# A change to a kernel

A Trainium2 kernel in Tile for eight cores. Each change is traced through the code before it is run; then its result is given, and at the end why.

## The inputs

From the reference program:

~~~python
D_MODEL = 1024
BATCH = 1
SEQ = 1024
DEPTH = 1
HEAD_DIM = 64
N_ATTN_HEADS = 16
D_ATTN = N_ATTN_HEADS * HEAD_DIM
N_RWKV_HEADS = D_MODEL // HEAD_DIM
D_RWKV = N_RWKV_HEADS * HEAD_DIM
ROPE_DIM = HEAD_DIM // 4
ROPE_THETA = 500000.0
DILATED_GROUPS = ((128, 1), (512, 4), (2048, 16))
BLOCK = 128
DECAY_LORA = 64
ICLR_LORA = 64
GATE_LORA = 128
D_FF = -(-8 * D_MODEL // (3 * 256)) * 256
RMS_EPS = 1e-6
GN_EPS = 64e-5
N_BRANCHES = 2
D_SHIFTED = 3 * D_RWKV + DECAY_LORA + ICLR_LORA + GATE_LORA
D_IN_PROJ = 3 * D_ATTN + D_SHIFTED + N_BRANCHES * D_MODEL
kernel_name = "hybrid_dilated_attn_rwkv7_block"
_drawn_inputs = setup_float32
def setup_float32(seed: int = 0) -> dict:
    key = jax.random.key(0)
    ks = jax.random.split(key, 22)
    f32 = jnp.float32
    L = DEPTH
    def nrm(k, shape, scale):
        return jax.random.normal(k, shape, f32) * scale
    return {
        "x": nrm(ks[0], (BATCH, SEQ, D_MODEL), 1.0),
        "norm_mix_g": 1.0 + nrm(ks[1], (L, D_MODEL), 0.02),
        "w_in": nrm(ks[2], (L, D_MODEL, D_IN_PROJ), D_MODEL ** -0.5),
        "shift_mu": jax.random.uniform(ks[3], (L, D_SHIFTED), f32),
        "decay_w0": jax.random.uniform(ks[4], (L, D_RWKV), f32, -6.0, 1.0),
        "decay_w2": nrm(ks[5], (L, DECAY_LORA, D_RWKV), 0.1 * DECAY_LORA ** -0.5),
        "iclr_a0": nrm(ks[6], (L, D_RWKV), 0.1),
        "iclr_a2": nrm(ks[7], (L, ICLR_LORA, D_RWKV), 0.1 * ICLR_LORA ** -0.5),
        "gate_g2": nrm(ks[8], (L, GATE_LORA, D_RWKV), GATE_LORA ** -0.5),
        "k_k": 0.85 + nrm(ks[9], (L, D_RWKV), 0.02),
        "k_a": 1.0 + nrm(ks[10], (L, D_RWKV), 0.02),
        "r_k": nrm(ks[11], (L, N_RWKV_HEADS, HEAD_DIM), 0.1),
        "ln_x_w": 1.0 + nrm(ks[12], (L, D_RWKV), 0.02),
        "ln_x_b": nrm(ks[13], (L, D_RWKV), 0.02),
        "proj_attn": nrm(ks[14], (L, D_ATTN, D_MODEL), D_ATTN ** -0.5),
        "proj_rwkv": nrm(ks[15], (L, D_RWKV, D_MODEL), D_RWKV ** -0.5),
        "w_out": nrm(ks[16], (L, D_MODEL, D_MODEL), D_MODEL ** -0.5),
        "norm_ffn_g": 1.0 + nrm(ks[17], (L, D_MODEL), 0.02),
        "ffn_w_gate": nrm(ks[18], (L, D_MODEL, D_FF), D_MODEL ** -0.5),
        "ffn_w_up": nrm(ks[19], (L, D_MODEL, D_FF), D_MODEL ** -0.5),
        "ffn_w_down": nrm(ks[20], (L, D_FF, D_MODEL), D_FF ** -0.5),
        "norm_final_g": 1.0 + nrm(ks[21], (D_MODEL,), 0.02),
    }
def setup_float32(seed=0):
    import zlib
    import numpy as np
    out = dict(_drawn_inputs(seed))
    spreads = {}
    factors = {'norm_mix_g': 4.18,
     'decay_w2': 64.0,
     'iclr_a0': 4.132,
     'iclr_a2': 4.331,
     'k_k': 200.0,
     'k_a': 8.0,
     'ln_x_w': 200.0,
     'ln_x_b': 200.0,
     'norm_ffn_g': 31.512,
     'norm_final_g': 20.729}
    for name, (base, spread) in spreads.items():
        noise = np.random.default_rng([zlib.crc32(name.encode()), seed]).standard_normal(out[name].shape)
        drawn = base * np.exp(spread * noise) if base else spread * noise
        out[name] = __import__('jax').numpy.asarray(drawn.astype(out[name].dtype))
    for name, factor in factors.items():
        out[name] = (out[name] * factor).astype(out[name].dtype)
    return out
def setup_inputs():
    return {k: jnp.asarray(v).astype(jnp.bfloat16) for k, v in setup_float32(0).items()}
~~~

## The kernel

This version passes the check below. Parts that the changes do not touch are left out, as marked.

~~~python
from collections import deque
from contextlib import ExitStack
import ml_dtypes
import numpy as np
import concourse.bass as bass
from concourse import mybir
from concourse.kernels.custom_comms.mesh import (
    tile_mesh_allgather_device,
    tile_mesh_alltoall_device,
)
F32 = mybir.dt.float32
BF = mybir.dt.bfloat16
OP = mybir.AluOpType
AF = mybir.ActivationFunctionType
AX = mybir.AxisListType
EIGHT = ("core_a", "core_b", "hbm")
GROUPS = [list(range(8))]
DECAY = float(np.exp(-0.5))
BIG = -1.0e30
T = 1024
NFF = 22
def input_shard_spec():
    row = (None, EIGHT)
    return {
        "x": (None, EIGHT, None),
        "decay_w2": (None, None, EIGHT),
        "iclr_a2": (None, None, EIGHT),
        "gate_g2": (None, None, EIGHT),
        "decay_w0": row,
        "iclr_a0": row,
        "k_k": row,
        "k_a": row,
        "ln_x_w": row,
        "ln_x_b": row,
        "r_k": (None, EIGHT, None),
    }
def _count(d):
    return (
        ((d >= 0) & (d <= 128)).astype(np.float32)
        + ((d >= 0) & (d <= 512) & (d % 4 == 0))
        + ((d >= 0) & (d % 16 == 0))
    )
# ... lines 43 to 47 left out
    stack_i = (pl[:, None] == i64[None]).astype(np.float32)
    stack_c = stack_i - 1.0 / 64
# ... lines 50 to 76 left out
    col = np.arange(T)
# ... lines 78 to 83 left out
def kernel(tc, ins, outs):
    nc = tc.nc
    pe, dve, act, pool, sp = nc.tensor, nc.vector, nc.scalar, nc.gpsimd, nc.sync
# ... lines 87 to 93 left out
    cp = stack.enter_context(tc.sbuf_pool(name="cst", bufs=1))
    tp = stack.enter_context(tc.sbuf_pool(name="tmp", bufs=2))
# ... lines 96 to 100 left out
    BANKS = {"r0": 2, "r1": 2, "f": 2, "a": 2}
    def order_after(later, earlier):
        tc.add_manual_dep(
            later.ins,
            earlier.ins.name,
            mybir.DependencyInfo(mybir.DependencyClass.NoSync, mybir.DependencyReason.DATA),
            reason="activation table order",
        )
    HF = range(2)
    sw = [prep.tile([128, 512], F32, name=f"sw{i}") for i in HF]
    S = [prep.tile([128, 512], F32, name=f"S{i}") for i in HF]
    hm = [prep.tile([128, 4, 128], BF, name=f"hm{i}") for i in HF]
    def bank(tag, name):
        return pp.tile([128, 512], F32, name=name, tag=tag, bufs=BANKS[tag])
    def cv(ap):
        return ap.rearrange("p (c t) -> p c t", t=64)
    def tv(ap):
        return ap.rearrange("p (a b) -> p a b", b=128)
    def flat(ap):
        return ap.rearrange("p a b -> p (a b)")
    def bc(ap, shape):
        return ap.to_broadcast(shape)
    x_own = cp.tile([128, T], BF, name="x_own")
    sp.dma_start(out=x_own[:], in_=ins["x"][0])
    rowsA = cp.tile([8, 128], BF, name="rowsA")
    sp.dma_start(out=rowsA[:], in_=ins["norm_mix_g"][0].rearrange("(a b) -> a b", b=128))
    cs = cp.tile([128, csmall.shape[1]], BF, name="cs")
    sp.dma_start(out=cs[:], in_=csmall_d[:, :])
    w_in = ins["w_in"][0].rearrange("(k p) c -> p k c", p=128)
    wl = prep.tile([128, 8, 256], BF, name="wl", tag="w4")
    sp.dma_start(out=wl[:], in_=w_in[:, :, 6144:6400])
    def gate(dst, src):
        dve.tensor_copy(dst, src)
    def load_cols(name, off, n=128, after=None):
        w = prep.tile([128, 8, n], BF, name=name, tag=f"w{n // 64}", bufs=(4 if n == 128 else 1))
        if after is not None:
            gate(w[0:1, 0, 0:1], after)
        sp.dma_start(out=w[:], in_=w_in[:, :, bass.ds(pid * n + off, n)])
        return w
    rows = cp.tile([32, 128], BF, name="rows")
# ... lines 141 to 144 left out
    )
    def row(q, i, n, ap):
        q.dma_start(out=rows[i : i + n, :], in_=ap)
    row(act, 19, 2, ins["shift_mu"][0, 3072:3328].rearrange("(a b) -> a b", b=128))
# ... lines 149 to 158 left out
    w2p = cp.tile([128, 128], BF, name="w2p")
    a2p = cp.tile([128, 128], BF, name="a2p")
    g2 = cp.tile([128, 128], BF, name="g2")
    dve.memset(w2p[64:128, :], 0.0)
    dve.memset(a2p[0:64, :], 0.0)
    sp.dma_start(out=w2p[0:64, :], in_=ins["decay_w2"][0])
    sp.dma_start(out=a2p[64:128, :], in_=ins["iclr_a2"][0])
    sp.dma_start(out=g2[:], in_=ins["gate_g2"][0])
    off = 0
    def take(n):
        nonlocal off
        v = cs[:, off : off + n]
        off += n
        return v
    ident = take(128)
    stack_i, stack_c, m_strict, m_incl, m1t = (take(64) for _ in range(5))
# ... lines 175 to 178 left out
    mhalf = cp.tile([128, 1], F32, name="mhalf")
    pool.memset(mhalf[:], -0.5)
    last_square, last_pow = [], []
    def rstd_of(halves, name):
        ss = []
        for i, src in enumerate(halves):
            junk = tp.tile([128, T // len(halves)], BF, name=f"{name}_j{i}", tag="junk", bufs=1)
            s_ = cp.tile([128, 1], F32, name=f"{name}_ss{i}")
            last_square[:] = [act.activation(junk[:], src, AF.Square, accum_out=s_[:])]
            ss.append(s_)
        ms = cp.tile([128, 1], F32, name=name + "_ms")
        dve.tensor_scalar(ms[:], ss[0][:], 1.0 / T, 1e-6, OP.mult, OP.add)
        for s_ in ss[1:]:
            m2 = cp.tile([128, 1], F32, name=name + "_ms2")
            dve.scalar_tensor_tensor(m2[:], s_[:], 1.0 / T, ms[:], OP.mult, OP.add)
            ms = m2
        rs = cp.tile([128, 1], F32, name=name + "_rs")
        last_pow[:] = [pool.tensor_tensor(rs[:], ms[:], mhalf[:, 0:1], OP.pow)]
        return rs
    def norm_T(halves, rs, gcols, dst, name):
        for hf in range(2):
            h = tp.tile([128, 512], BF, name=f"{name}_h{hf}", tag="t1", bufs=4)
            dve.tensor_scalar(h[:], halves[hf], rs[:, 0:1], None, OP.mult)
            ps = bank(f"r{hf}", f"{name}_p{hf}")
            for k in range(4):
                pe.matmul(
                    ps[:, 128 * k : 128 * k + 128], lhsT=h[:, 128 * k : 128 * k + 128], rhs=ident, start=True, stop=True
                )
            dve.tensor_tensor(dst[hf], tv(ps[:]), bc(gcols(hf).unsqueeze(2), [128, 4, 128]), OP.mult)
# ... lines 208 to 212 left out
    gmix = cp.tile([128, 8], F32, name="gmix")
    dve.tensor_copy(gmix[:], vga[:, 0:8])
    hT = [prep.tile([128, 8, 4, 128], BF, name=f"hT{i}") for i in range(2)]
    def two(p, name, shape=(128, 512), dt=BF, tag=None, bufs=None):
        kw = {} if tag is None else {"tag": tag, "bufs": bufs}
        return [p.tile(list(shape), dt, name=f"{name}{hf}", **kw) for hf in HF]
    zeroed = []
    def new_bd(name, eng):
        ts = two(core, name, (128, 8, 128))
        for t_ in ts:
            for ap in (t_[0:64, :, 64:128], t_[64:128, :, 0:64]):
                z = eng.memset(ap, 0.0)
                if eng is pool:
                    zeroed.append(z)
        return ts
    def c3(name, p=core):
        return two(p, name, (128, 8, 64))
    vps = bank("f", "vps")
    pe.matmul(vps[:, 0:32], lhsT=rows[:], rhs=ident[0:32, 0:32], start=True, stop=True)
    vec = cp.tile([128, 32], F32, name="vec")
    dve.tensor_copy(vec[:], vps[:, 0:32])
    omu = cp.tile([128, 5], F32, name="omu")
    dve.tensor_scalar(omu[:], vec[:, 16:21], -1.0, 1.0, OP.mult, OP.add)
    nkk = cp.tile([128, 2], F32, name="nkk")
    dve.tensor_scalar(nkk[:, 0:1], vec[:, 23:24], -1.0, None, OP.mult)
    dve.tensor_scalar(nkk[:, 1:2], vec[:, 24:25], -1.0, 1.0, OP.mult, OP.add)
    cbias = cp.tile([128, 2], F32, name="cbias")
    dve.memset(cbias[:, 0:1], 20.0 * float(np.log(2.0)))
    dve.memset(cbias[:, 1:2], 64e-5)
    def col(i):
        return vec[:, i : i + 1]
    norm_T(xh, rs1, lambda hf: gmix[:, 4 * hf : 4 * hf + 4], [t[:] for t in hm], "n1")
    bdb, bda, bdA, bdT0 = (new_bd(n, dve) for n in ("bdb", "bda", "bdA", "bdT0"))
    bdk, bdv, bdAk, bdP, bdVc = (new_bd(n, pool) for n in ("bdk", "bdv", "bdAk", "bdP", "bdVc"))
    smask = core.tile([128, 512], BF, name="smask")
    zeroed.append(pool.memset(smask[:], 1.0))
    pool.memset(cv(smask[:])[:, :, 0:1], 0.0)
    k_s, r_s, v_s = two(prep, "k_s"), two(core, "r_s"), two(core, "v_s")
    a_s, g_s = two(prep, "a_s"), two(core, "g_s")
    Pi, Pib, un, kkp, kka, km = (two(prep, n) for n in ("Pi", "Pib", "un", "kkp", "kka", "km"))
    P = two(core, "P", (128, 8, 66))
    rt, at, dpc, bv = c3("rt"), c3("at"), c3("dpc"), two(core, "bv")
    for hf in HF:
        pool.memset(P[hf][:, :, 0:1], 1.0)
    ms_ = {n: tp.tile([128, T + 2], BF, name="m" + n, tag="m" + n, bufs=1) for n in "kr"}
# ... lines 258 to 260 left out
    QA = [core.tile([128, T], BF, name=f"QA{h}") for h in range(2)]
    KA = [core.tile([128, T], BF, name=f"KA{h}") for h in range(2)]
    VA = core.tile([128, 8, 2, 66], BF, name="VA")
    ones = cp.tile([128, 128], BF, name="ones")
# ... lines 265 to 269 left out
    gtr = cp.tile([128, 8, 256], BF, name="gtr")
    obr = cp.tile([128, 8, 128], BF, name="obr")
    oar = cp.tile([128, 8, 128], BF, name="oar")
# ... lines 273 to 286 left out
    lora = prep.tile([128, 8, 258], BF, name="lora")
    lm = cp.tile([128, 258], BF, name="lm")
    lmu = cp.tile([128, 2, 130], BF, name="lmu")
# ... lines 290 to 312 left out
    for z in zeroed:
        tc.add_manual_dep(
# ... lines 315 to 318 left out
        )
    def proj_part(ps, w, c0, hf, ks):
        for k in ks:
            pe.matmul(
                tv(ps[:]),
                lhsT=w[:, k, c0 : c0 + 128],
                rhs=hT[k // 4][:, 4 * hf : 4 * hf + 4, k % 4, :],
                start=(k == 0),
                stop=(k == 7),
            )
    def mix(m, ps, j, dst, hf):
        o = 512 * hf
        act.activation(m[:, o + 1 : o + 513], ps[:], AF.Identity, scale=col(16 + j))
        dve.scalar_tensor_tensor(dst[:], ps[:], omu[:, j : j + 1], m[:, o : o + 512], OP.mult, OP.add)
    def lin(w, rhs, tag, name):
        ps = bank(tag, name)
        pe.matmul(tv(ps[:]), lhsT=w, rhs=rhs, start=True, stop=True)
        return ps
    def bd_parts(t_):
        return t_[0:64, :, 0:64], t_[64:128, :, 64:128]
    def bd_copy(dst, src3, e0, e1):
        d0, d1 = bd_parts(dst)
        e0(d0, src3[0:64])
        e1(d1, src3[64:128])
    vcp, acp, pcp = dve.tensor_copy, act.copy, pool.tensor_copy
    def c8(lhs, rhs, ps, start=True):
        v = cv(ps[:])
        for c in range(8):
            pe.matmul(v[:, c, :], lhsT=lhs[:, c, :], rhs=rhs(c), start=start, stop=(start or c == 7))
    def of(t_):
        return lambda c: t_[:, c, :]
    def mask8(m):
        return bc(m.unsqueeze(1), [128, 8, 64])
    att, sec, pend = deque(), deque(), []
    def flush():
        while pend:
            pend.pop(0)()
    def fill(t, qs=None):
        for q in qs or (sec, att):
            while t > 0 and q:
                cost, mm, ev = q.popleft()
                mm()
                flush()
                if ev:
                    pend.append(ev)
                t -= cost
    def unit_proj(w, c0, hf, name, ev):
        box = []
        def mm(ks):
            def go():
                if not box:
                    box.append(bank("a", name))
                proj_part(box[0], w(), c0, hf, ks)
            return go
        for q in range(4):
            att.append((0.53, mm(range(2 * q, 2 * q + 2)), (lambda: ev(box[0])) if q == 3 else None))
    wbox = {}
    def unit_rope(n, hf, dst):
        s_ = slice(512 * hf, 512 * hf + 512)
        qc = tp.tile([128, 512], BF, name=f"{n}c{hf}", tag="qc", bufs=2)
        qs = tp.tile([128, 512], BF, name=f"{n}s{hf}", tag="qs", bufs=2)
        def ev(ps):
            qb = tp.tile([128, 512], BF, name=f"{n}b{hf}", tag="qb")
            act.copy(qb[:], ps[:])
            dve.tensor_tensor(qc[:], qb[:], cosf[:, s_], OP.mult)
            dve.tensor_tensor(qs[:], qb[:], sinf[:, s_], OP.mult)
        unit_proj(lambda: wbox[n], 0, hf, f"p{n}{hf}", ev)
        box = []
        def rot_mm():
            box.append(bank("a", f"p{n}2{hf}"))
            pe.matmul(box[0][:], lhsT=ident, rhs=qc[:], start=True, stop=False)
            pe.matmul(box[0][:], lhsT=rot, rhs=qs[:], start=False, stop=True)
        def rot_ev():
            act.copy(dst[0][0:64, s_], box[0][0:64, :])
            act.copy(dst[1][0:64, s_], box[0][64:128, :])
        return (0.53, rot_mm, rot_ev)
    def unit_va(hf):
        box = []
        def mm(b):
            def go():
                if not box:
                    box.append(bank("a", f"vap{hf}"))
                for k in range(8):
                    pe.matmul(
                        box[0][:, 128 * b : 128 * b + 128],
                        lhsT=hT[k // 4][:, 4 * hf + b, k % 4, :],
                        rhs=wbox["va"][:, k, :],
                        start=(k == 0),
                        stop=(k == 7),
                    )
            return go
        def ev():
            act.copy(VA[:, 4 * hf : 4 * hf + 4, :, 0:64], box[0][:].rearrange("p (b h d) -> p b h d", b=4, h=2))
        for b in range(4):
            att.append((0.53, mm(b), ev if b == 3 else None))
    gts = prep.tile([128, 8, 2, 128], BF, name="gts")
    rots = []
    for n, dst in (("q", QA), ("k", KA)):
        for hf in HF:
# ... lines 418 to 424 left out
        for hf in HF:
# ... lines 426 to 432 left out
    def send_gates():
        flush()
        tile_mesh_alltoall_device(tc, gtr[:], gts[:].rearrange("p s b t -> p s (b t)"), replica_groups=GROUPS)
    att.append((0.0, send_gates, None))
    lazy = {}
    def stream(p, ap, shape, name):
        w = p.tile(shape, BF, name=name, tag="wstream")
        sp.dma_start(out=w[:], in_=ap)
        return w
    def kview(name):
        return ins[name][0].rearrange("(k p) c -> p k c", p=128)
    def open_released():
        nonlocal right
        right.close()
        right = ExitStack()
        pr2 = right.enter_context(tc.sbuf_pool(name="pr2", bufs=1, side="right", reuse_waits="tile"))
        wR = right.enter_context(tc.sbuf_pool(name="wR", bufs=5, side="right", reuse_waits="tile"))
        lazy["wR"] = wR
        for n in ("proj_rwkv", "proj_attn"):
# ... lines 452 to 455 left out
        lazy["gfin"] = pr2.tile([128, T], BF, name="gfin")
        sp.dma_start(out=lazy["gfin"][:], in_=ins["norm_final_g"][:].unsqueeze(0).to_broadcast([128, T]))
        for h in range(2):
            lazy[f"PT{h}"] = pr2.tile([128, 36, 128], BF, name=f"PT{h}")
        lazy["oTok"] = pr2.tile([128, 8, 128], BF, name="oTok")
        lazy["oaT"] = pr2.tile([128, 8, 128], BF, name="oaT")
    att.append((0.0, open_released, None))
    def unit_max(h, b, D, mx, mx2):
        n = 128 * (b + 1)
        for s0 in range(0, n, 512):
            s1 = min(n, s0 + 512)
            box = []
            def mm(s0=s0, s1=s1, box=box):
                box.append(bank("a", "psc"))
                pe.matmul(
                    box[0][:, 0 : s1 - s0],
                    lhsT=QA[h][0:64, 128 * b : 128 * b + 128],
                    rhs=KA[h][0:64, s0:s1],
                    start=True,
                    stop=True,
                )
            def ev(s0=s0, s1=s1, box=box):
                junk = tp.tile([128, 512], BF, name="mjunk", tag="mjunk", bufs=1)
                dve.tensor_tensor_reduce(
                    junk[:, 0 : s1 - s0],
                    box[0][:, 0 : s1 - s0],
                    mbias[:, T - n + s0 : T - n + s1],
                    1.0,
                    -3.0e38,
                    OP.add,
                    OP.max,
                    mx[:, b : b + 1] if s0 == 0 else mx2[:, b - 4 : b - 3],
                )
                if s1 == n:
                    if b >= 4:
                        dve.tensor_tensor(mx[:, b : b + 1], mx[:, b : b + 1], mx2[:, b - 4 : b - 3], OP.max)
                    dve.tensor_scalar(D[:, b, :], ident, mx[:, b : b + 1], -1.0, OP.mult, OP.mult)
            att.append(((s1 - s0) / 1950.0, mm, ev))
    def unit_negmax(h, hf, D):
        box = []
        def mm():
            box.append(bank("a", "pmr"))
            pe.matmul(box[0][:], lhsT=ones[:], rhs=flat(D[:, 4 * hf : 4 * hf + 4, :]), start=True, stop=True)
        att.append((0.26, mm, lambda: act.copy(QA[h][64:65, 512 * hf : 512 * hf + 512], box[0][64:65, :])))
    base = [sum(8 - j for j in range(kb)) for kb in range(8)]
    def unit_exp(h, kb):
        n = T - 128 * kb
        for s0 in range(0, n, 512):
            s1 = min(n, s0 + 512)
            box = []
            def mm(s0=s0, s1=s1, box=box):
                box.append(bank("a", "psT"))
                pe.matmul(
                    box[0][:, 0 : s1 - s0],
                    lhsT=KA[h][:, 128 * kb : 128 * kb + 128],
                    rhs=QA[h][:, 128 * kb + s0 : 128 * kb + s1],
                    start=True,
                    stop=True,
                )
            def ev(s0=s0, s1=s1, box=box):
                dst = flat(lazy[f"PT{h}"][:, base[kb] + s0 // 128 : base[kb] + s1 // 128, :])
                act.activation(dst, box[0][:, 0 : s1 - s0], AF.Exp, scale=0.125)
                dve.tensor_tensor(dst, dst, mcnt[:, s0:s1], OP.mult)
            att.append(((s1 - s0) / 1950.0, mm, ev))
    def unit_pv(h, hf):
        box = []
        def mm(bb):
            def go():
                if not box:
                    box.append(bank("a", "po"))
                b = 4 * hf + bb
                for kb in range(b + 1):
                    pe.matmul(
                        box[0][:, 65 * bb : 65 * bb + 65],
                        lhsT=lazy[f"PT{h}"][:, base[kb] + b - kb, :],
                        rhs=VA[:, kb, h, 0:65],
                        start=(kb == 0),
                        stop=(kb == b),
                    )
            return go
        def ev():
            pv = box[0][:, 0:260].rearrange("p (b d) -> p b d", d=65)
            rec = tp.tile([128, 4, 1], F32, name="rec", tag="rec")
            dve.reciprocal(rec[:], pv[:, :, 64:65])
            dve.tensor_tensor(
                lazy["oTok"][:, 4 * hf : 4 * hf + 4, 64 * h : 64 * h + 64],
                pv[:, :, 0:64],
                bc(rec[:], [128, 4, 64]),
                OP.mult,
            )
        for bb in range(4):
            att.append((0.035 * (4 * hf + bb + 1), mm(bb), ev if bb == 3 else None))
    def unit_oT(hf):
        box = []
        def mm():
            box.append(bank("a", "ot"))
            for b in range(4):
                pe.matmul(
                    box[0][:, 128 * b : 128 * b + 128],
                    lhsT=lazy["oTok"][:, 4 * hf + b, :],
                    rhs=ident,
                    start=True,
                    stop=True,
                )
        att.append((0.26, mm, lambda: lazy.update(last=act.copy(lazy["oaT"][:, 4 * hf : 4 * hf + 4, :], tv(box[0][:])))))
    Ds = []
    for h in range(2):
        D = tp.tile([128, 8, 128], BF, name=f"D{h}", tag="D", bufs=2)
        mx = cp.tile([128, 8], F32, name=f"mx{h}")
        mx2 = cp.tile([128, 4], F32, name=f"mx2{h}")
        Ds.append(D)
        for b in range(8):
            unit_max(h, b, D, mx, mx2)
        if h == 0:
            for hf in HF:
                unit_negmax(0, hf, D)
    for kb in range(8):
        unit_exp(0, kb)
    for hf in HF:
        unit_negmax(1, hf, Ds[1])
    for kb in range(4):
        unit_exp(1, kb)
    for hf in HF:
        unit_pv(0, hf)
    for kb in range(4, 8):
        unit_exp(1, kb)
    for hf in HF:
        unit_pv(1, hf)
    for hf in HF:
        unit_oT(hf)
# ... lines 586 to 589 left out
    pr = [bank("a", f"pr{hf}") for hf in HF]
    early, rest = range(0, 4), range(4, 8)
    for w, pss in ((wk, pk), (wr, pr)):
        for hf in HF:
            proj_part(pss[hf], w, 0, hf, early)
    for hf in HF:
        proj_part(pk[hf], wk, 0, hf, rest)
    after = hT[0][0:1, 0, 0, 0:1]
    wv = load_cols("wv", 5120, after=after)
    wbox["q"] = load_cols("wq", 0, after=after)
    cb = prep.tile([128, 2, T], BF, name="cb")
    gate(cb[0:1, 0, 0:1], after)
    sp.dma_start(out=cb[:], in_=cbig_d[:, 0 : 2 * T].rearrange("p (a b) -> p a b", b=T))
# ... lines 603 to 613 left out
    cm = core.tile([128, 2, T], BF, name="cm")
    gate(cm[0:1, 0, 0:1], lora[0:1, 0, 0:1])
    sp.dma_start(out=cm[:], in_=cbig_d[:, 2 * T : 4 * T].rearrange("p (a b) -> p a b", b=T))
    mbias, mcnt = cm[:, 0, :], cm[:, 1, :]
    def lo(hf, b, ps_=slice(0, 128)):
        return lora[ps_, 4 * hf : 4 * hf + 4, 128 * b : 128 * b + 128]
    for hf in HF:
        act.activation(lo(hf, 0, slice(0, 64)), lo(hf, 0, slice(0, 64)), AF.Tanh)
    for hf in HF:
# ... lines 623 to 625 left out
    for hf in HF:
# ... lines 627 to 633 left out
    for hf in HF:
# ... lines 635 to 638 left out
    pv = [bank(f"r{hf}", f"pv{hf}") for hf in HF]
    proj_part(pv[0], wv, 0, 0, range(4))
    nps = [lin(headones, tv(sq[hf][:]), "f", f"nps{hf}") for hf in HF]
    for hf in HF:
# ... lines 643 to 647 left out
    for hf in HF:
        dve.tensor_scalar(un[hf][:], k_s[hf][:], nkk[:, 0:1], None, OP.mult)
    for hf in HF:
# ... lines 651 to 654 left out
    for hf in HF:
        act.activation(ms_["r"][:, 512 * hf + 1 : 512 * hf + 513], pr[hf][:], AF.Identity, scale=col(16))
        for q, d in enumerate(bd_parts(bdb[hf])):
            hs = slice(64 * q, 64 * q + 64)
            dve.tensor_tensor(d, cv(kka[hf][:])[hs], cv(Pib[hf][:])[hs], OP.mult)
    for hf in HF:
        dve.scalar_tensor_tensor(
            r_s[hf][:], pr[hf][:], omu[:, 0:1], ms_["r"][:, 512 * hf : 512 * hf + 512], OP.mult, OP.add
        )
        act.activation(ms_["v"][:, 512 * hf + 1 : 512 * hf + 513], pv[hf][:], AF.Identity, scale=col(18))
    bdT = [bdT0, bda]
    At = c3("At")
    Tt = two(core, "Tt", (128, 8, 64), tag="Tt", bufs=4)
    Tn = two(core, "Tn", (128, 8, 64), tag="Tn", bufs=4)
    X = two(core, "X", (128, 8, 128))
    Vc, Bh, Rb, Rk = c3("Vc"), c3("Bh"), c3("Rb"), c3("Rk")
    bdB, bdK = bdv, bdb
    pAt = []
    for hf in HF:
        pAt.append(bank(f"r{hf}", f"pAt{hf}"))
        c8(bdb[hf], of(at[hf]), pAt[hf])
    for hf in HF:
        dve.tensor_tensor(At[hf][:], cv(pAt[hf][:]), mask8(m_strict), OP.mult)
        bd_copy(bdA[hf], At[hf][:], acp, pcp)
        dve.tensor_tensor(Tt[hf][:], At[hf][:], mask8(m1t), OP.mult)
        dve.tensor_tensor(Tt[hf][:], Tt[hf][:], mask8(stack_i), OP.add)
        bd_copy(bdT[0][hf], Tt[hf][:], vcp, vcp)
    for hf in HF:
        act.activation(Pi[hf][:], S[hf][:], AF.Exp, scale=DECAY)
        pool.tensor_tensor(dpc[hf][:], mask8(stack_i), bc(P[hf][:, :, 64:65], [128, 8, 64]), OP.mult)
        dve.tensor_scalar(km[hf][:], a_s[hf][:], col(24), nkk[:, 1:2], OP.mult, OP.add)
        dve.tensor_tensor(km[hf][:], km[hf][:], k_s[hf][:], OP.mult)
    for hf in HF:
        dve.scalar_tensor_tensor(
            v_s[hf][:], pv[hf][:], omu[:, 2:3], ms_["v"][:, 512 * hf : 512 * hf + 512], OP.mult, OP.add
        )
        bd_copy(bdv[hf], cv(v_s[hf][:]), acp, pcp)
        dve.tensor_tensor(rt[hf][:], cv(r_s[hf][:]), P[hf][:, :, 1:65], OP.mult)
        d0, d1 = bd_parts(bdk[hf])
        dve.tensor_tensor(d0, cv(km[hf][:])[0:64], cv(Pi[hf][:])[0:64], OP.mult)
        pool.tensor_tensor(d1, cv(km[hf][:])[64:128], cv(Pi[hf][:])[64:128], OP.mult)
    def simple(tag_name, mmf, evf, cost=0.27):
        box = []
        def mm():
            box.append(bank("f", tag_name))
            mmf(box[0])
        sec.append((cost, mm, lambda: evf(box[0])))
    def ev_ak(hf):
        def ev(ps):
            for q, d in enumerate(bd_parts(bdAk[hf])):
                hs = slice(64 * q, 64 * q + 64)
                dve.tensor_tensor(d, cv(ps[:])[hs], bc(m_strict[hs].unsqueeze(1), [64, 8, 64]), OP.mult)
        return ev
    def secondary(hf):
        def ev_vc(ps):
            act.copy(Vc[hf][:], cv(ps[:]))
            bd_copy(bdVc[hf], Vc[hf][:], pcp, pcp)
        def ev_bh(ps):
            act.copy(Bh[hf][:], cv(ps[:]))
            bd_copy(bdB[hf], Bh[hf][:], pcp, pcp)
        simple("pXa", lambda ps: c8(bda[hf], lambda c: stack_i, ps), lambda ps: act.copy(X[hf][:, :, 0:64], cv(ps[:])))
        simple("pVc", lambda ps: c8(bdv[hf], lambda c: stack_c, ps), ev_vc)
        simple("pAk", lambda ps: c8(bdk[hf], of(at[hf]), ps), ev_ak(hf))
        simple("pBh", lambda ps: c8(bdb[hf], of(dpc[hf]), ps), ev_bh)
        simple(
            "pRb",
            lambda ps: c8(bdb[hf], of(rt[hf]), ps),
            lambda ps: dve.tensor_tensor(Rb[hf][:], cv(ps[:]), mask8(m_incl), OP.mult),
        )
    def secondary2(hf):
        simple("pXv", lambda ps: c8(bdAk[hf], of(Vc[hf]), ps), lambda ps: act.copy(X[hf][:, :, 64:128], cv(ps[:])))
        simple("pKh", lambda ps: c8(bdk[hf], of(dpc[hf]), ps), lambda ps: bd_copy(bdK[hf], cv(ps[:]), acp, acp))
        simple(
            "pRk",
            lambda ps: c8(bdk[hf], of(rt[hf]), ps),
            lambda ps: dve.tensor_tensor(Rk[hf][:], cv(ps[:]), mask8(m_incl), OP.mult),
        )
    def secondary3(hf):
        pb = tp.tile([128, 512], BF, name=f"pb{hf}", tag="t1", bufs=4)
        def pre():
            dve.scalar_tensor_tensor(pb[:], r_s[hf][:], col(27), km[hf][:], OP.mult, OP.mult)
        def mm(ps):
            pe.matmul(ps[:], lhsT=headones, rhs=pb[:], start=True, stop=True)
        sec.insert(len(sec) - 4, (0.0, pre, None))
        simple("bps", mm, lambda ps: dve.tensor_tensor(bv[hf][:], ps[:], v_s[hf][:], OP.mult))
        simple(
            "pg",
            lambda ps: pe.matmul(tv(ps[:]), lhsT=g2[:], rhs=lo(hf, 1), start=True, stop=True),
            lambda ps: act.copy(g_s[hf][:], ps[:]),
        )
    for hf in HF:
        secondary(hf)
    for hf in HF:
        secondary2(hf)
    for hf in HF:
        secondary3(hf)
    fill(2.1, (att,))
    for hf in HF:
        ps = bank(f"r{hf}", f"pTn{hf}")
        c8(bdT[0][hf], lambda c: stack_i, ps)
        act.copy(Tn[hf][:], cv(ps[:]))
        fill(0.5)
    todo = []
    for L in range(5):
        Q, n2, t2, pq = [], [], [], []
        for hf in HF:
            pq.append(bank(f"r{hf}", "pQ"))
            c8(bdA[hf], of(Tn[hf]), pq[hf])
        for hf in HF:
            q_ = core.tile([128, 8, 64], BF, name=f"Q{L}{hf}", tag="Q", bufs=2)
            dve.tensor_tensor(q_[:], cv(pq[hf][:]), mask8(lev[L]), OP.mult)
            bd_copy(bdP[hf], q_[:], vcp, vcp)
            Q.append(q_)
            if todo:
                todo.pop(0)()
        fill(0.6)
        for hf in HF:
            old = bdT[L % 2][hf]
            if L < 4:
                ps = bank(f"r{hf}", "pTn2")
                pe.matmul(ps[:], lhsT=ident, rhs=flat(Tn[hf][:]), start=True, stop=False)
                c8(old, of(Q[hf]), ps, start=False)
                n_ = core.tile([128, 8, 64], BF, name=f"Tn{L + 1}{hf}", tag="Tn", bufs=4)
# ... lines 778 to 782 left out
            t_ = core.tile([128, 8, 64], BF, name=f"Tt{L + 1}{hf}", tag="Tt", bufs=4)
# ... lines 784 to 792 left out
        Tt = t2
    fill(10.0, (sec,))
    flush()
    bdTf = bdT[1]
    bdW, bdU, bdM, bdS = bdT[0], bdA, bdP, bdk
    U, Nn, Qt, Sall = c3("U"), c3("Nn"), c3("Qt"), c3("Sall")
    obT = core.tile([128, 8, 128], BF, name="obT")
    for hf in HF:
        ps = bank(f"r{hf}", "pW")
        c8(bdTf[hf], lambda c: X[hf][:, c, 0:64], ps)
        bd_copy(bdW[hf], cv(ps[:]), vcp, acp)
        ps = bank(f"r{hf}", "pU")
# ... lines 805 to 808 left out
    for hf in HF:
        ps = bank(f"r{hf}", "pMt")
        pe.matmul(ps[:], lhsT=ident, rhs=flat(dpc[hf][:]), start=True, stop=False)
        c8(bdW[hf], of(Bh[hf]), ps, start=False)
        bd_copy(bdM[hf], cv(ps[:]), acp, vcp)
        ps = bank(f"r{hf}", "pNn")
# ... lines 815 to 819 left out
    for hf in HF:
        ps = bank("f", "pQt")
        pe.matmul(ps[:], lhsT=ident, rhs=flat(rt[hf][:]), start=True, stop=False)
        c8(bdW[hf], of(Rb[hf]), ps, start=False)
        act.copy(Qt[hf][:], cv(ps[:]))
    yps = []
    def y_start(hf):
        yps.append(bank("f", f"yp{hf}"))
        yv = cv(yps[hf][:])
        for c in range(8):
            pe.matmul(yv[:, c, :], lhsT=bdU[hf][:, c, :], rhs=Rb[hf][:, c, :], start=(c == 0), stop=False)
            pe.matmul(yv[:, c, :], lhsT=bdVc[hf][:, c, :], rhs=Rk[hf][:, c, :], start=False, stop=False)
    def y_end(hf):
        yv = cv(yps[hf][:])
        for c in range(8):
            if hf or c:
                pe.matmul(yv[:, c, :], lhsT=bdS[hf][:, c, :], rhs=Qt[hf][:, c, :], start=False, stop=(c == 7))
    rvs, yqs = [], []
    def gn_a(hf):
        yq = tp.tile([128, 512], BF, name=f"yq{hf}", tag="t1", bufs=4)
        act.activation(yq[:], yps[hf][:], AF.Square)
        yqs.append(yq)
    def gn_b(hf):
        rv = tp.tile([128, 512], F32, name=f"rv{hf}", tag="rv")
        ps = bank(f"r{hf}", "vp")
        pe.matmul(ps[:], lhsT=headones, rhs=yqs[hf][:], start=True, stop=True)
        act.activation(rv[:], ps[:], AF.Ln, scale=1.0 / 64, bias=cbias[:, 1:2])
        act.activation(rv[:], rv[:], AF.Exp, scale=-0.5)
        dve.tensor_tensor(rv[:], yps[hf][:], rv[:], OP.mult)
        dve.scalar_tensor_tensor(rv[:], rv[:], col(25), bv[hf][:], OP.mult, OP.add)
        dve.scalar_tensor_tensor(
            flat(obT[:, 4 * hf : 4 * hf + 4, :]), rv[:], col(26), g_s[hf][:], OP.add, OP.mult
        )
# ... lines 853 to 855 left out
    for c in range(2, 16):
        h0, c0 = divmod(c - 1, 8)
# ... lines 858 to 867 left out
        elif c == 7:
            bd_copy(bdS[0], Sall[0][:], pcp, pcp)
            fill(0.3)
        elif c == 12:
            y_end(0)
            gn_a(0)
        elif c == 15:
            gn_b(0)
        else:
            fill(0.3)
    bd_copy(bdS[1], Sall[1][:], vcp, vcp)
    fill(0.5)
    y_end(1)
    gn_a(1)
    fill(0.8)
    gn_b(1)
    tile_mesh_alltoall_device(tc, obr[:], obT[:], replica_groups=GROUPS)
    fill(1000.0)
    flush()
    tile_mesh_alltoall_device(tc, oar[:], lazy["oaT"][:], replica_groups=GROUPS)
    manual.__exit__(None, None, None)
    w_pr, w_pa, w_wo, wR, gfin, last = (
# ... lines 890 to 892 left out
    left = ExitStack()
    wL = left.enter_context(tc.sbuf_pool(name="wL", bufs=6, reuse_waits="tile"))
    bp = left.enter_context(tc.sbuf_pool(name="phb", bufs=1, reuse_waits="tile"))
    w_wo.append(stream(wL, kview("w_out")[:, :, 512:1024], [128, 8, 512], "w_out1"))
    gt = flat(gtr[:])
    silu_set = act.preload_act_table_set("silu_and_others")
    order_after(silu_set, last)
# ... lines 900 to 902 left out
    def proj_T(w, rhs, tag, name):
        ps = bank(tag, name)
        for fb in range(4):
            for k in range(8):
                pe.matmul(
                    ps[:, 128 * fb : 128 * fb + 128],
                    lhsT=w[:, k, 128 * fb : 128 * fb + 128],
                    rhs=rhs[:, k, :],
                    start=(k == 0),
                    stop=(k == 7),
                )
        return ps
    mT = [bp.tile([128, 4, 128], BF, name=f"mT{i}") for i in range(2)]
    mb = [bp.tile([128, 512], F32, name=f"mb{i}") for i in range(2)]
    ma = [bp.tile([128, 512], F32, name=f"ma{i}") for i in range(2)]
    for hf in HF:
# ... lines 919 to 921 left out
    for hf in HF:
# ... lines 923 to 926 left out
    x2 = [bp.tile([128, 512], F32, name=f"x2{i}") for i in range(2)]
    for hf in HF:
        ps = bank("f", "pwo")
# ... lines 930 to 934 left out
    h2 = [bp.tile([128, 4, 128], BF, name=f"h2{i}") for i in range(2)]
    norm_T(x2h, rs2, lambda hf: vec[:, 8 + 4 * hf : 12 + 4 * hf], [t[:] for t in h2], "n2")
    ffT = bp.tile([128, NFF, 128], BF, name="ffT")
    vg, vu = kview("ffn_w_gate"), kview("ffn_w_up")
    for j in range(6):
        n = min(512, 2816 - 512 * j)
        cols = slice(512 * j, 512 * j + n)
        cg = stream(wL, vg[:, :, cols], [128, 8, n], f"fg{j}")
        cu = stream(wL, vu[:, :, cols], [128, 8, n], f"fu{j}")
        pg_, pu_ = bank(f"r{j % 2}", "pfg"), bank("a", "pfu")
        for w, ps in ((cg, pg_), (cu, pu_)):
            for fb in range(n // 128):
                for k in range(8):
# ... lines 948 to 954 left out
        sg = tp.tile([128, 512], BF, name="sg", tag="t1", bufs=4)
# ... lines 956 to 958 left out
    x3 = [bp.tile([128, 512], F32, name=f"x3{i}") for i in range(2)]
    for hf in HF:
# ... lines 961 to 970 left out
    fin = bp.tile([128, T], BF, name="fin")
    for hf in HF:
        s = slice(512 * hf, 512 * hf + 512)
        dve.scalar_tensor_tensor(fin[:, s], x3h[hf], rs3[:, 0:1], gfin[:, s], OP.mult, OP.mult)
    allo = bp.tile([128, 8, T], BF, name="allo")
    tile_mesh_allgather_device(tc, allo[:], fin[:], "R p f -> S p R f", replica_groups=GROUPS)
    sp.dma_start(out=out[0].rearrange("(r p) d -> p r d", p=128), in_=allo[:])
# ... lines 978 to 981 left out
~~~

## The check

Each version is built for the chip and then run in the instruction-level simulator with its race detector on. The run must end, and the outputs must be finite and agree with the reference within bounds. A version can fail by a data race, a semaphore race, a deadlock, NaN or inf, wrong values, a read of memory that it has not written, or a refusal by the build. The simulator fills memory that was never written with NaN and refuses most reads of bytes that still belong to an earlier tile. Tile gives a tile its slot at its first write; tiles of one tag take their slots in the order in which the code first writes them, while other ready work may be reordered; a deadlock over slots is found when the kernel is built.

## Change 1, to the kernel above

~~~diff
--- before.py
+++ after.py
@@ -19,6 +19,7 @@
 BIG = -1.0e30
 T = 1024
 NFF = 22
+FILL_T = 1.0
 def input_shard_spec():
     row = (None, EIGHT)
     return {
@@ -349,25 +350,29 @@
         return lambda c: t_[:, c, :]
     def mask8(m):
         return bc(m.unsqueeze(1), [128, 8, 64])
-    att, sec, pend = deque(), deque(), []
-    def flush():
-        while pend:
-            pend.pop(0)()
+    att, sec, pend = deque(), deque(), deque()
+    spread = {"tags": ("a",), "n": 0, "depth": 1}
+    def atag():
+        spread["n"] += 1
+        return spread["tags"][spread["n"] % len(spread["tags"])]
+    def flush(keep=0):
+        while len(pend) > keep:
+            pend.popleft()()
     def fill(t, qs=None):
         for q in qs or (sec, att):
             while t > 0 and q:
                 cost, mm, ev = q.popleft()
                 mm()
-                flush()
+                flush(spread["depth"] - 1)
                 if ev:
                     pend.append(ev)
                 t -= cost
-    def unit_proj(w, c0, hf, name, ev):
+    def unit_proj(w, c0, hf, name, ev, tag="a"):
         box = []
         def mm(ks):
             def go():
                 if not box:
-                    box.append(bank("a", name))
+                    box.append(bank(tag, name))
                 proj_part(box[0], w(), c0, hf, ks)
             return go
         for q in range(4):
@@ -382,7 +387,7 @@
             act.copy(qb[:], ps[:])
             dve.tensor_tensor(qc[:], qb[:], cosf[:, s_], OP.mult)
             dve.tensor_tensor(qs[:], qb[:], sinf[:, s_], OP.mult)
-        unit_proj(lambda: wbox[n], 0, hf, f"p{n}{hf}", ev)
+        unit_proj(lambda: wbox[n], 0, hf, f"p{n}{hf}", ev, "f" if n == "q" else "a")
         box = []
         def rot_mm():
             box.append(bank("a", f"p{n}2{hf}"))
@@ -466,7 +471,7 @@
             s1 = min(n, s0 + 512)
             box = []
             def mm(s0=s0, s1=s1, box=box):
-                box.append(bank("a", "psc"))
+                box.append(bank(atag(), "psc"))
                 pe.matmul(
                     box[0][:, 0 : s1 - s0],
                     lhsT=QA[h][0:64, 128 * b : 128 * b + 128],
@@ -494,7 +499,7 @@
     def unit_negmax(h, hf, D):
         box = []
         def mm():
-            box.append(bank("a", "pmr"))
+            box.append(bank(atag(), "pmr"))
             pe.matmul(box[0][:], lhsT=ones[:], rhs=flat(D[:, 4 * hf : 4 * hf + 4, :]), start=True, stop=True)
         att.append((0.26, mm, lambda: act.copy(QA[h][64:65, 512 * hf : 512 * hf + 512], box[0][64:65, :])))
     base = [sum(8 - j for j in range(kb)) for kb in range(8)]
@@ -504,7 +509,7 @@
             s1 = min(n, s0 + 512)
             box = []
             def mm(s0=s0, s1=s1, box=box):
-                box.append(bank("a", "psT"))
+                box.append(bank(atag(), "psT"))
                 pe.matmul(
                     box[0][:, 0 : s1 - s0],
                     lhsT=KA[h][:, 128 * kb : 128 * kb + 128],
@@ -515,14 +520,14 @@
             def ev(s0=s0, s1=s1, box=box):
                 dst = flat(lazy[f"PT{h}"][:, base[kb] + s0 // 128 : base[kb] + s1 // 128, :])
                 act.activation(dst, box[0][:, 0 : s1 - s0], AF.Exp, scale=0.125)
-                dve.tensor_tensor(dst, dst, mcnt[:, s0:s1], OP.mult)
+                (pool if kb % 3 == 1 else dve).tensor_tensor(dst, dst, mcnt[:, s0:s1], OP.mult)
             att.append(((s1 - s0) / 1950.0, mm, ev))
     def unit_pv(h, hf):
         box = []
         def mm(bb):
             def go():
                 if not box:
-                    box.append(bank("a", "po"))
+                    box.append(bank(atag(), "po"))
                 b = 4 * hf + bb
                 for kb in range(b + 1):
                     pe.matmul(
@@ -548,7 +553,7 @@
     def unit_oT(hf):
         box = []
         def mm():
-            box.append(bank("a", "ot"))
+            box.append(bank(atag(), "ot"))
             for b in range(4):
                 pe.matmul(
                     box[0][:, 128 * b : 128 * b + 128],
@@ -558,27 +563,34 @@
                     stop=True,
                 )
         att.append((0.26, mm, lambda: lazy.update(last=act.copy(lazy["oaT"][:, 4 * hf : 4 * hf + 4, :], tv(box[0][:])))))
-    Ds = []
-    for h in range(2):
-        D = tp.tile([128, 8, 128], BF, name=f"D{h}", tag="D", bufs=2)
-        mx = cp.tile([128, 8], F32, name=f"mx{h}")
-        mx2 = cp.tile([128, 4], F32, name=f"mx2{h}")
-        Ds.append(D)
-        for b in range(8):
-            unit_max(h, b, D, mx, mx2)
-        if h == 0:
-            for hf in HF:
-                unit_negmax(0, hf, D)
-    for kb in range(8):
-        unit_exp(0, kb)
+    Ds = [tp.tile([128, 8, 128], BF, name=f"D{h}", tag="D", bufs=2) for h in range(2)]
+    mxs = [(cp.tile([128, 8], F32, name=f"mx{h}"), cp.tile([128, 4], F32, name=f"mx2{h}")) for h in range(2)]
+    for b in range(8):
+        unit_max(0, b, Ds[0], *mxs[0])
+    for hf in HF:
+        unit_negmax(0, hf, Ds[0])
+    def alternate(first, second):
+        nonlocal att
+        whole, parts = att, []
+        for f in (first, second):
+            att = deque()
+            f()
+            parts.append(att)
+        att = whole
+        while parts[0] or parts[1]:
+            for p_ in parts:
+                if p_:
+                    att.append(p_.popleft())
+    alternate(
+        lambda: [unit_exp(0, kb) for kb in range(8)],
+        lambda: [unit_max(1, b, Ds[1], *mxs[1]) for b in range(8)],
+    )
     for hf in HF:
         unit_negmax(1, hf, Ds[1])
-    for kb in range(4):
-        unit_exp(1, kb)
-    for hf in HF:
-        unit_pv(0, hf)
-    for kb in range(4, 8):
-        unit_exp(1, kb)
+    alternate(
+        lambda: [unit_exp(1, kb) for kb in range(8)],
+        lambda: [unit_pv(0, hf) for hf in HF],
+    )
     for hf in HF:
         unit_pv(1, hf)
     for hf in HF:
@@ -657,11 +669,6 @@
         for q, d in enumerate(bd_parts(bdb[hf])):
             hs = slice(64 * q, 64 * q + 64)
             dve.tensor_tensor(d, cv(kka[hf][:])[hs], cv(Pib[hf][:])[hs], OP.mult)
-    for hf in HF:
-        dve.scalar_tensor_tensor(
-            r_s[hf][:], pr[hf][:], omu[:, 0:1], ms_["r"][:, 512 * hf : 512 * hf + 512], OP.mult, OP.add
-        )
-        act.activation(ms_["v"][:, 512 * hf + 1 : 512 * hf + 513], pv[hf][:], AF.Identity, scale=col(18))
     bdT = [bdT0, bda]
     At = c3("At")
     Tt = two(core, "Tt", (128, 8, 64), tag="Tt", bufs=4)
@@ -673,26 +680,35 @@
     for hf in HF:
         pAt.append(bank(f"r{hf}", f"pAt{hf}"))
         c8(bdb[hf], of(at[hf]), pAt[hf])
+    fill(1.6, (att,))
     for hf in HF:
         dve.tensor_tensor(At[hf][:], cv(pAt[hf][:]), mask8(m_strict), OP.mult)
         bd_copy(bdA[hf], At[hf][:], acp, pcp)
         dve.tensor_tensor(Tt[hf][:], At[hf][:], mask8(m1t), OP.mult)
         dve.tensor_tensor(Tt[hf][:], Tt[hf][:], mask8(stack_i), OP.add)
         bd_copy(bdT[0][hf], Tt[hf][:], vcp, vcp)
-    for hf in HF:
+        ps = bank(f"r{hf}", f"pTn{hf}")
+        c8(bdT[0][hf], lambda c: stack_i, ps)
+        act.copy(Tn[hf][:], cv(ps[:]))
+        dve.scalar_tensor_tensor(
+            r_s[hf][:], pr[hf][:], omu[:, 0:1], ms_["r"][:, 512 * hf : 512 * hf + 512], OP.mult, OP.add
+        )
+        fill(1.0, (att,))
+    for hf in HF:
+        pool.tensor_tensor(dpc[hf][:], mask8(stack_i), bc(P[hf][:, :, 64:65], [128, 8, 64]), OP.mult)
+    def inputs(hf):
         act.activation(Pi[hf][:], S[hf][:], AF.Exp, scale=DECAY)
-        pool.tensor_tensor(dpc[hf][:], mask8(stack_i), bc(P[hf][:, :, 64:65], [128, 8, 64]), OP.mult)
+        act.activation(ms_["v"][:, 512 * hf + 1 : 512 * hf + 513], pv[hf][:], AF.Identity, scale=col(18))
         dve.tensor_scalar(km[hf][:], a_s[hf][:], col(24), nkk[:, 1:2], OP.mult, OP.add)
         dve.tensor_tensor(km[hf][:], km[hf][:], k_s[hf][:], OP.mult)
-    for hf in HF:
+        d0, d1 = bd_parts(bdk[hf])
+        pool.tensor_tensor(d1, cv(km[hf][:])[64:128], cv(Pi[hf][:])[64:128], OP.mult)
+        dve.tensor_tensor(d0, cv(km[hf][:])[0:64], cv(Pi[hf][:])[0:64], OP.mult)
         dve.scalar_tensor_tensor(
             v_s[hf][:], pv[hf][:], omu[:, 2:3], ms_["v"][:, 512 * hf : 512 * hf + 512], OP.mult, OP.add
         )
-        bd_copy(bdv[hf], cv(v_s[hf][:]), acp, pcp)
+        bd_copy(bdv[hf], cv(v_s[hf][:]), pcp, pcp)
         dve.tensor_tensor(rt[hf][:], cv(r_s[hf][:]), P[hf][:, :, 1:65], OP.mult)
-        d0, d1 = bd_parts(bdk[hf])
-        dve.tensor_tensor(d0, cv(km[hf][:])[0:64], cv(Pi[hf][:])[0:64], OP.mult)
-        pool.tensor_tensor(d1, cv(km[hf][:])[64:128], cv(Pi[hf][:])[64:128], OP.mult)
     def simple(tag_name, mmf, evf, cost=0.27):
         box = []
         def mm():
@@ -712,18 +728,26 @@
         def ev_bh(ps):
             act.copy(Bh[hf][:], cv(ps[:]))
             bd_copy(bdB[hf], Bh[hf][:], pcp, pcp)
+        return ev_vc, ev_bh
+    def u_xa(hf):
         simple("pXa", lambda ps: c8(bda[hf], lambda c: stack_i, ps), lambda ps: act.copy(X[hf][:, :, 0:64], cv(ps[:])))
-        simple("pVc", lambda ps: c8(bdv[hf], lambda c: stack_c, ps), ev_vc)
+    def u_vc(hf):
+        simple("pVc", lambda ps: c8(bdv[hf], lambda c: stack_c, ps), secondary(hf)[0])
+    def u_ak(hf):
         simple("pAk", lambda ps: c8(bdk[hf], of(at[hf]), ps), ev_ak(hf))
-        simple("pBh", lambda ps: c8(bdb[hf], of(dpc[hf]), ps), ev_bh)
+    def u_bh(hf):
+        simple("pBh", lambda ps: c8(bdb[hf], of(dpc[hf]), ps), secondary(hf)[1])
+    def u_rb(hf):
         simple(
             "pRb",
             lambda ps: c8(bdb[hf], of(rt[hf]), ps),
             lambda ps: dve.tensor_tensor(Rb[hf][:], cv(ps[:]), mask8(m_incl), OP.mult),
         )
-    def secondary2(hf):
+    def u_xv(hf):
         simple("pXv", lambda ps: c8(bdAk[hf], of(Vc[hf]), ps), lambda ps: act.copy(X[hf][:, :, 64:128], cv(ps[:])))
-        simple("pKh", lambda ps: c8(bdk[hf], of(dpc[hf]), ps), lambda ps: bd_copy(bdK[hf], cv(ps[:]), acp, acp))
+    def u_kh(hf):
+        simple("pKh", lambda ps: c8(bdk[hf], of(dpc[hf]), ps), lambda ps: bd_copy(bdK[hf], cv(ps[:]), acp, vcp))
+    def u_rk(hf):
         simple(
             "pRk",
             lambda ps: c8(bdk[hf], of(rt[hf]), ps),
@@ -735,25 +759,25 @@
             dve.scalar_tensor_tensor(pb[:], r_s[hf][:], col(27), km[hf][:], OP.mult, OP.mult)
         def mm(ps):
             pe.matmul(ps[:], lhsT=headones, rhs=pb[:], start=True, stop=True)
-        sec.insert(len(sec) - 4, (0.0, pre, None))
+        late.append((0.0, pre, None))
         simple("bps", mm, lambda ps: dve.tensor_tensor(bv[hf][:], ps[:], v_s[hf][:], OP.mult))
         simple(
             "pg",
             lambda ps: pe.matmul(tv(ps[:]), lhsT=g2[:], rhs=lo(hf, 1), start=True, stop=True),
             lambda ps: act.copy(g_s[hf][:], ps[:]),
         )
-    for hf in HF:
-        secondary(hf)
-    for hf in HF:
-        secondary2(hf)
+    late = []
     for hf in HF:
         secondary3(hf)
-    fill(2.1, (att,))
-    for hf in HF:
-        ps = bank(f"r{hf}", f"pTn{hf}")
-        c8(bdT[0][hf], lambda c: stack_i, ps)
-        act.copy(Tn[hf][:], cv(ps[:]))
-        fill(0.5)
+    late += list(sec)
+    sec.clear()
+    per_level = [
+        [(u_xa, 0), (u_xa, 1), (u_bh, 0)],
+        [(u_bh, 1), (u_vc, 0), (u_ak, 0)],
+        [(u_rb, 0), (u_vc, 1), (u_ak, 1)],
+        [(u_xv, 0), (u_xv, 1), (u_rb, 1), (u_kh, 0)],
+        [(u_kh, 1), (u_rk, 0), (u_rk, 1)],
+    ]
     todo = []
     for L in range(5):
         Q, n2, t2, pq = [], [], [], []
@@ -767,7 +791,12 @@
             Q.append(q_)
             if todo:
                 todo.pop(0)()
-        fill(0.6)
+        if L < 2:
+            inputs(L)
+        for f, hf in per_level[L]:
+            f(hf)
+        fill(1.2, (sec,))
+        fill(FILL_T, (att,))
         for hf in HF:
             old = bdT[L % 2][hf]
             if L < 4:
@@ -793,6 +822,7 @@
         Tt = t2
     fill(10.0, (sec,))
     flush()
+    sec.extend(late)
     bdTf = bdT[1]
     bdW, bdU, bdM, bdS = bdT[0], bdA, bdP, bdk
     U, Nn, Qt, Sall = c3("U"), c3("Nn"), c3("Qt"), c3("Sall")
@@ -871,17 +901,17 @@
         elif c == 12:
             y_end(0)
             gn_a(0)
-        elif c == 15:
-            gn_b(0)
         else:
             fill(0.3)
     bd_copy(bdS[1], Sall[1][:], vcp, vcp)
-    fill(0.5)
+    gn_b(0)
+    fill(0.3)
     y_end(1)
     gn_a(1)
-    fill(0.8)
+    fill(0.5)
     gn_b(1)
     tile_mesh_alltoall_device(tc, obr[:], obT[:], replica_groups=GROUPS)
+    spread.update(tags=("a", "r0", "r1", "f"), depth=4)
     fill(1000.0)
     flush()
     tile_mesh_alltoall_device(tc, oar[:], lazy["oaT"][:], replica_groups=GROUPS)
@@ -893,7 +923,12 @@
     left = ExitStack()
     wL = left.enter_context(tc.sbuf_pool(name="wL", bufs=6, reuse_waits="tile"))
     bp = left.enter_context(tc.sbuf_pool(name="phb", bufs=1, reuse_waits="tile"))
-    w_wo.append(stream(wL, kview("w_out")[:, :, 512:1024], [128, 8, 512], "w_out1"))
+    def stream_late(ap, shape, name):
+        w = wL.tile(shape, BF, name=name, tag="wstream")
+        gate(w[0:1, 0, 0:1], oar[0:1, 0, 0:1])
+        sp.dma_start(out=w[:], in_=ap)
+        return w
+    w_wo.append(stream_late(kview("w_out")[:, :, 512:1024], [128, 8, 512], "w_out1"))
     gt = flat(gtr[:])
     silu_set = act.preload_act_table_set("silu_and_others")
     order_after(silu_set, last)
@@ -939,8 +974,9 @@
     for j in range(6):
         n = min(512, 2816 - 512 * j)
         cols = slice(512 * j, 512 * j + n)
-        cg = stream(wL, vg[:, :, cols], [128, 8, n], f"fg{j}")
-        cu = stream(wL, vu[:, :, cols], [128, 8, n], f"fu{j}")
+        load = stream_late if j < 3 else lambda *a_: stream(wL, *a_)
+        cg = load(vg[:, :, cols], [128, 8, n], f"fg{j}")
+        cu = load(vu[:, :, cols], [128, 8, n], f"fu{j}")
         pg_, pu_ = bank(f"r{j % 2}", "pfg"), bank("a", "pfu")
         for w, ps in ((cg, pg_), (cu, pu_)):
             for fb in range(n // 128):
~~~

### Trace

1. Hunks, in order.
   - `FILL_T = 1.0` is a new constant.
   - `pend` becomes a deque; `flush(keep)`, `spread` and `atag()` set which PSUM tag a unit takes and how many evictions wait.
   - `unit_proj` gains `tag`, so "q" projections use tag `f`.
   - `psc`, `pmr`, `psT`, `po` and `ot` take `atag()`.
   - The mask multiply of `unit_exp` goes to Pool when `kb % 3 == 1`.
   - `alternate` interleaves the exp units with the max units of head 1, then with PV of head 0.
   - The `r_s` and `ms_["v"]` work moves later. `pTn` moves into the `At` loop. `inputs(hf)` gathers Pi, km, bdk, v_s, bdv and rt.
   - `secondary` is cut into `u_*` units issued by `per_level`; `secondary3` goes to `late`.
   - `gn_b(0)` moves, `spread` is widened near the end, and `stream_late` gates weight loads on `oar`.

2. Queue helpers. With `depth` 1, `flush(spread["depth"] - 1)` is `flush(0)`, so each pop runs `mm()` and then every earlier eviction, as before. `atag()` with one tag gives `spread["n"] % 1`, index 0, always "a". Nothing differs until the final `spread.update`.

3. "q" on tag `f`. Does this meet held "a" banks? `pr` holds both "a" banks until `r_s[hf]` reads them, and `r_s` now comes after `fill(1.6, (att,))`. That fill pops four pieces (3 × 0.53 = 1.59, so a fourth runs). If the first four are one "q" projection, they use `f`, whose `nps` banks are consumed earlier. The order of units at lines 418 to 432 is left out, so later pops cannot be placed exactly.

4. Pool multiply. `dst` lies in `PT{h}` and `mcnt` in `cm`, both SBUF tiles; the Trainium skill's PSUM page bars GpSimd from PSUM only, so the operands are legal. Tile orders the Exp on ScalarE before it.

5. `alternate`. Units of each list keep their own order. `unit_exp(0, kb)` needs row 64 of `QA[0]`, written by `unit_negmax(0, ...)` queued ahead. `unit_negmax(1, ...)` follows all of head 1's max units and precedes `unit_exp(1, ...)`. The PV units of head 0 follow all of `unit_exp(0, ...)`. Every entry still has its producer before it in the queue.

6. Longer life of `pv`. `pv[hf]` sits in tag `r{hf}` (two banks), and its last reader is now in `inputs(hf)`, at L = 0 for hf 0 and L = 1 for hf 1. `pAt`, `pTn` and `pQ` pass through the other bank, each evicted by a printed `dve` or `act` line before the next is allocated. The reads of `pv` need only `vec`, `omu` and `ms_["v"]`, not those banks' results. The tail of each level (lines 778 to 792) is left out, so a slot cycle there is neither shown nor excluded.

7. Aliases must be checked against the new unit order. Three exist: `bdT = [bdT0, bda]` and `bdB, bdK = bdv, bdb`. First `bda`: `u_xa` reads it, and the level-0 end may overwrite it as `bdT[1]`. `per_level[0]` is Xa0, Xa1, Bh0, costing 0.81 in all, below 1.2, so `fill(1.2, (sec,))` issues all three before that end. This one holds.

8. Second, `bdK` is `bdb`. `u_kh` evicts into `bdb[hf]`, while `u_bh` and `u_rb` read it. For hf 0: Bh at level 0, Rb at level 2, Kh at level 3. For hf 1: Bh at level 1, Rb at level 3, Kh at level 4. Both readers precede the overwrite, and level 3 totals 1.08, so its queue drains too.

9. Third, `bdB` is `bdv`. `ev_bh` does `bd_copy(bdB[hf], Bh[hf][:], pcp, pcp)`, writing the two diagonal blocks of `bdv[hf]`. The value `u_vc` needs there comes from `bd_copy(bdv[hf], cv(v_s[hf][:]), pcp, pcp)` in `inputs`. Does `u_vc` read before `ev_bh` writes? Removed order: `pXa`, `pVc`, `pAk`, `pBh`, so yes. New order by hand for hf 0:
   - L = 0: `inputs(0)` writes `bdv[0]` with v. Sec pops Xa0, Xa1 and Bh0; `ev_bh(0)` goes to `pend`.
   - L = 0, `fill(FILL_T, (att,))`: the first pop runs its `mm`, then `flush(0)` runs `ev_bh(0)`, and `bdv[0]` now holds Bh.
   - L = 1: sec holds Bh1, Vc0, Ak0. Even with `att` empty, popping Bh1 would flush `ev_bh(0)` first. Then `c8(bdv[0], lambda c: stack_c, ps)` reads Bh in place of v.

10. The same for hf 1. `inputs(1)` writes `bdv[1]` at L = 1, and Bh1 is the first unit popped there. Popping Vc0 flushes `ev_bh(1)`, which overwrites `bdv[1]`. `(u_vc, 1)` is in `per_level[2]`, so it also reads Bh. No line writes v into `bdv` again.

11. Would anything flag this other than values? The reads are of written bytes of the same tile, and Tile orders each access by dependence: v written, Bh written, then read. It is therefore no race and no unwritten read. `Vc` becomes the centred Bh instead of the centred v. It feeds `X[..., 64:128]` through `pXv`, and `bdVc` feeds `y_start`, so the RWKV output for all eight chunks of both halves is built from the wrong vectors. `bv` still uses the proper `v_s`, but that is only an added term. Bh is a product of finite inputs, and the Ln has its 64e-5 bias, so no printed step yields NaN.

12. Remaining places. `late` is `[pre0, pre1, bps0, pg0, bps1, pg1]`, so each `pb` is written before its matmul. These take tag `f`, as `yps` does; where `y_start` stands among the fills is left out (lines 853 to 867), so a bank cycle cannot be settled. In the last fill, `depth` 4 keeps three evictions pending over four tags of two banks. Rotation over four tags gives each unit's tag back four units later, with a bank to spare. `stream_late` writes one element from `oar` before the DMA, and `oar` is received by the all-to-all issued above it; `gate` runs on VectorE on SBUF and matches dtype BF.

13. Forecast. The certain fault on every schedule is step 9: Bh overwrites v in `bdv` before `pVc` reads it, for both halves, giving finite but wrong outputs. A slot deadlock around the `f` or `r` tags at build would be met earlier, but rests on lines left out and is only possible. Wrong values rank first.

Verdict before the run: it gives wrong values (chance of passing: 3 in 100).

### Result

The version read memory that it had not written, or went out of bounds.

~~~text
concourse.bass_interp.WorkerFailure: Worker process crashed during simulation: 1 (exit code 1), 2 (exit code 1), 3 (exit code 1), 4 (exit code 1), 5 (exit code 1), 6 (exit code 1), 7 (exit code 1), 8 (exit code 1)
Worker 1 raised RuntimeError: Attempt to read data for sbuf tensor D0_351 (id: 110) accessed memory that's partially uninitialized
(The other workers' errors are in this exception's `raised`, and on stderr.)
~~~

## Trying a fix

Worker 1 reports a read of D0 that is partly unwritten; the numbers 351 and 110 only label the tile. `unit_negmax(0, 1, Ds[0])` reads blocks 4 to 7, and the evictions of `unit_max` write them. `spread.update(..., depth=4)` sets the fault off: `flush(3)` leaves three evictions. After the first negmax matmul these are block 6's second part and both parts of block 7, so the second matmul is traced before their writes. That this falls in the last fill is likely, since lines 418 to 432 are left out. The same slip stands at QA row 64, D1, late PT1 blocks and `oTok`. A repair can drain `pend` ahead of the matmuls that consume evictions still pending; zero-cost `flush` entries do, keeping depth 4 elsewhere. Step 9's overwrite of `bdv` is mended by placing each Bh after its Vc.

~~~diff
--- before.py
+++ after.py
@@ -568,6 +568,10 @@
     for b in range(8):
         unit_max(0, b, Ds[0], *mxs[0])
+    def drain():
+        att.append((0.0, flush, None))
+    drain()
     for hf in HF:
         unit_negmax(0, hf, Ds[0])
+    drain()
     def alternate(first, second):
         nonlocal att
@@ -586,12 +590,16 @@
         lambda: [unit_max(1, b, Ds[1], *mxs[1]) for b in range(8)],
     )
+    drain()
     for hf in HF:
         unit_negmax(1, hf, Ds[1])
+    drain()
     alternate(
         lambda: [unit_exp(1, kb) for kb in range(8)],
         lambda: [unit_pv(0, hf) for hf in HF],
     )
+    drain()
     for hf in HF:
         unit_pv(1, hf)
+    drain()
     for hf in HF:
         unit_oT(hf)
@@ -773,7 +781,7 @@
     sec.clear()
     per_level = [
-        [(u_xa, 0), (u_xa, 1), (u_bh, 0)],
-        [(u_bh, 1), (u_vc, 0), (u_ak, 0)],
-        [(u_rb, 0), (u_vc, 1), (u_ak, 1)],
+        [(u_xa, 0), (u_xa, 1), (u_vc, 0)],
+        [(u_bh, 0), (u_vc, 1), (u_ak, 0)],
+        [(u_rb, 0), (u_bh, 1), (u_ak, 1)],
         [(u_xv, 0), (u_xv, 1), (u_rb, 1), (u_kh, 0)],
         [(u_kh, 1), (u_rk, 0), (u_rk, 1)],
~~~

Six drains put the evictions of D, QA row 64, PT1 and `oTok` before their matmuls. The new levels keep three units each, run Vc before Bh and Bh before Kh for both halves, and finish both Xa at level 0. Tags and bank counts stay; evictions only come earlier. The risk is a further fault behind this one: rope or projection units at depth 4, or a slot cycle, in lines left out. The build passed before, which favours a pass. Chance of passing: 77 in 100.

The patched version passed the check.

The pass confirms the patch as a whole. The patched version was not run on a chip. It cures both faults and gives up pending evictions at six points. "evictions only come earlier" holds for the drains, but each Bh now stands one level later. The new `per_level` order was not tested alone. `rot_mm` also reads `qc` and `qs` without a drain. Where it is queued is left out, but the passing run met no unwritten read there, so it needs a drain only if it comes to stand where their eviction is still pending.

## Why change 1 failed

Tile draws a dependency from the accesses traced so far, so a read emitted before its write cannot depend on it. Before the change every `flush()` emptied `pend`, which left one eviction pending at most when an `mm` ran, and the first `pmr` cleared block 7 before the second. With `depth=4`, up to four can be pending at an `mm`. The only printed reads of `D0` are the `pmr` matmuls, and at `depth` 1 both find their blocks written, so the message itself places the second one in the last fill. The same program order could feed stale bytes into head 0's shift row for the last 256 queries on hardware too; what that does to the output was not run.

The trace in hindsight. Step 5 did not go far enough: "Every entry still has its producer before it in the queue." It checked the order of queue entries, but `D` is produced by an eviction, which `fill` moves to `pend` and emits later. Step 12 had the deciding number, "`depth` 4 keeps three evictions pending", and tested it only against banks. Setting it against `mm()` standing ahead of `flush(...)` would have shown the unwritten blocks.

Step 12's "with a bank to spare" is also off: when a unit's `mm` runs, four evictions can be pending, so the unit four back and the new one fill both banks of that tag. Step 7's "Three exist" is a miscount: `bdW, bdU, bdM, bdS = bdT[0], bdA, bdP, bdk` gives four more aliases, which do no harm here because they stand after `fill(10.0, (sec,))` and `flush()`.

The fault of steps 9 and 10 stands in the code: `ev_bh` overwrites `bdv` before `pVc` reads it. The failing run reported no values, so that effect was not run. Step 13 was wrong to rank wrong values first: the unwritten read stops the run before any output is compared. The patched version lacks this fault too: its `per_level` issues `(u_vc, 0)` before `(u_bh, 0)` and `(u_vc, 1)` before `(u_bh, 1)`.

To carry over. When a change lets evictions lag further behind their matmuls, count for each matmul which of its SBUF operands are written by an eviction still pending when it is emitted, and not only whether the PSUM banks suffice.
